# A change to a kernel

A Trainium2 kernel in Tile. Each change is traced through the code before it is run; then its result is given, and at the end why.

## The inputs

From the reference program:

~~~python
D_MODEL = 2048
BATCH = 1
SEQ = 256
DEPTH = 1
HEAD_DIM = 128
ATTN_WIDTH = D_MODEL // 2
N_ATTN_HEADS = ATTN_WIDTH // HEAD_DIM
CONV_WIDTH = D_MODEL - ATTN_WIDTH
CONV_K = 3
IN_WIDTH = 3 * ATTN_WIDTH + 3 * CONV_WIDTH
D_FF = ((8 * D_MODEL // 3 + 255) // 256) * 256
N_MOD = 9
Q_BLOCK = 128
FFN_RES = 0.5
EPS = 1e-6
kernel_name = "hymba_stickbreak_shortconv_macaron_adaln"
_drawn_inputs = setup_inputs
def setup_inputs(seed: int = 0) -> dict:
    key = jax.random.key(seed)
    ks = jax.random.split(key, 13)
    f32 = jnp.float32
    def nrm(k, shape, scale):
        return jax.random.normal(k, shape, f32) * scale
    return {
        "x": nrm(ks[0], (BATCH, SEQ, D_MODEL), 1.0),
        "c": nrm(ks[1], (BATCH, D_MODEL), 1.0),
        "w_ada": nrm(ks[2], (DEPTH, D_MODEL, N_MOD * D_MODEL), 0.5 * D_MODEL ** -0.5),
        "b_ada": nrm(ks[3], (DEPTH, N_MOD * D_MODEL), 0.02),
        "w1_gu": nrm(ks[4], (DEPTH, D_MODEL, 2 * D_FF), D_MODEL ** -0.5),
        "w1_down": nrm(ks[5], (DEPTH, D_FF, D_MODEL), D_FF ** -0.5),
        "w_in": nrm(ks[6], (DEPTH, D_MODEL, IN_WIDTH), D_MODEL ** -0.5),
        "q_norm_w": 1.0 + nrm(ks[7], (DEPTH, HEAD_DIM), 0.02),
        "k_norm_w": 1.0 + nrm(ks[8], (DEPTH, HEAD_DIM), 0.02),
        "conv_w": nrm(ks[9], (DEPTH, CONV_K, CONV_WIDTH), CONV_K ** -0.5),
        "w_out": nrm(ks[10], (DEPTH, D_MODEL, D_MODEL), D_MODEL ** -0.5),
        "w2_gu": nrm(ks[11], (DEPTH, D_MODEL, 2 * D_FF), D_MODEL ** -0.5),
        "w2_down": nrm(ks[12], (DEPTH, D_FF, D_MODEL), D_FF ** -0.5),
    }
def setup_inputs(seed=0):
    import zlib
    import numpy as np
    out = dict(_drawn_inputs(seed))
    spreads = {}
    factors = {'q_norm_w': 28.813, 'k_norm_w': 25.244}
    for name, (base, spread) in spreads.items():
        noise = np.random.default_rng([zlib.crc32(name.encode()), seed]).standard_normal(out[name].shape)
        drawn = base * np.exp(spread * noise) if base else spread * noise
        out[name] = __import__('jax').numpy.asarray(drawn.astype(out[name].dtype))
    for name, factor in factors.items():
        out[name] = (out[name] * factor).astype(out[name].dtype)
    return out
~~~

## The kernel

This version passes the check below.

~~~python
import math
from collections import deque
from contextlib import ExitStack
import concourse.bass as bass
import concourse.tile as tile
from concourse import mybir
from concourse._compat import with_exitstack
from concourse.masks import make_identity
F32 = mybir.dt.float32
F32R = mybir.dt.float32r
AF = mybir.ActivationFunctionType
ALU = mybir.AluOpType
AX = mybir.AxisListType
P = 128
T = 256
D = 2048
KD = D // P
FF = 5632
H = 8
HD = 128
AW = 1024
EPS = 1e-6
NEG = -1.0e30
NRAW = 5
AHEAD = 4
NT2 = 6
W0, W1, W2, W3, W4 = 1.0, 0.5, 1.0, 1.0, 0.0
CUT = -1
GO = 6
ATT0 = 4
QP = 4
ST = 2
DB, DQ, DS, DL, DT = 1, 1, 0, 0, 0
OUT = 3
LAG = 0
CB = 2
CW = CB * P
PE_KS = (3, 7, 11)
KEEP = 2
LAST = (0, 1, 4, 5, 2, 3, 6, 7, 10, 8, 9)
SET_A = (0, 1, 2, 3, 10)
SET_B = (4, 5, 6, 7, 8, 9)
GROUPS = ((0, 6), (6, 11))
class Kern:
    def __init__(self, ctx, tc, x, c, w_ada, b_ada, w1_gu, w1_down, w_in, q_norm_w, k_norm_w,
                 conv_w, w_out, w2_gu, w2_down, out):
        self.tc, self.nc = tc, tc.nc
        self.x, self.c, self.out = x[0], c, out[0]
        self.w_ada, self.b_ada = w_ada[0], b_ada
        self.w1_gu, self.w1_down, self.w2_gu, self.w2_down = w1_gu[0], w1_down[0], w2_gu[0], w2_down[0]
        self.w_in, self.w_out = w_in[0], w_out[0]
        self.qn_w, self.kn_w, self.conv_w = q_norm_w, k_norm_w, conv_w[0]
        pool = lambda name, bufs, **kw: ctx.enter_context(tc.tile_pool(name=name, bufs=bufs, **kw))
        self.const = pool("const", 1)
        self.big = pool("big", 6)
        self.rawp = pool("rawp", NRAW)
        self.hip = pool("hip", AHEAD + 1)
        self.lop = pool("lop", AHEAD + 1)
        self.adap = pool("adap", 1)
        self.ev = pool("ev", 2)
        self.t2 = pool("t2", NT2)
        self.small = pool("small", 2)
        self.psA = pool("psA", 6, space=bass.MemoryType.PSUM)
        self.psM = pool("psM", 2, space=bass.MemoryType.PSUM)
        self.n = 0
        self.later = deque()
        self.soft = deque()
        self.have = set()
    def nm(self, s):
        self.n += 1
        return f"{s}_{self.n}"
    def tmp(self):
        return self.t2.tile([P, 520], F32, tag="t2", name=self.nm("t2"))
    def misc(self):
        return self.psM.tile([P, 512], F32, tag="m", name=self.nm("m"))
    def acc(self):
        return [self.psA.tile([P, 512], F32, tag="acc", name=self.nm("acc")) for _ in range(2)]
    def bigt(self, dt=F32R):
        return self.big.tile([P, 4, 2, T], dt, tag="big", name=self.nm("big"))
    def tiny(self, w=8, tag="tiny"):
        return self.small.tile([P, w], F32, tag=f"{tag}{w}", name=self.nm(tag))
    def constants(self):
        nc = self.nc
        self.ident = self.const.tile([P, P], F32, name="ident")
        make_identity(nc, self.ident)
        self.ones = self.const.tile([P, P], F32, name="ones")
        nc.vector.memset(self.ones, 1.0)
        self.epsb = self.const.tile([P, 1], F32, name="epsb")
        nc.vector.memset(self.epsb, EPS)
        self.later_keys = self.const.tile([P, P], F32, name="later_keys")
        nc.gpsimd.memset(self.later_keys, 1.0)
        nc.gpsimd.affine_select(out=self.later_keys, in_=self.later_keys, compare_op=ALU.is_gt, fill=0.0,
                                base=0, pattern=[[-1, P]], channel_multiplier=1)
        self.causal = self.const.tile([P, 384], F32, name="causal")
        nc.gpsimd.memset(self.causal, 0.0)
        for o in (0, 256):
            nc.gpsimd.affine_select(out=self.causal[:, o:o + P], in_=self.causal[:, o:o + P], compare_op=ALU.is_gt,
                                    fill=NEG, base=0, pattern=[[1, P]], channel_multiplier=-1)
        self.quad = self.const.tile([P, P], F32, name="quad")
        nc.vector.tensor_add(self.quad[:, 0:32], self.ident[:, 0:32], self.ident[:, 32:64])
        for q in (2, 3):
            nc.vector.tensor_add(self.quad[:, 0:32], self.quad[:, 0:32], self.ident[:, 32 * q:32 * q + 32])
        for q in (1, 2, 3):
            nc.vector.tensor_copy(self.quad[:, 32 * q:32 * q + 32], self.quad[:, 0:32])
    def vectors(self):
        nc = self.nc
        crow = self.tmp()
        nc.scalar.dma_start(crow[0:16, 0:P], self.c.rearrange("o (j p) -> (o j) p", p=P))
        self.load_x()
        nc.scalar.preload_act_table(AF.Silu)
        ps = self.misc()
        nc.tensor.transpose(ps[:, 0:16], crow[0:16, 0:P], self.ident[0:16, 0:16])
        self.cact = self.const.tile([P, 16], F32, name="cact")
        nc.scalar.activation(self.cact, ps[:, 0:16], AF.Silu)
        rows = self.tmp()
        b = self.b_ada.rearrange("o (j p) -> (o j) p", p=P)
        self.row_loads = [(rows[:, 0:P], b[0:P]), (rows[0:16, P:2 * P], b[P:144]),
                          (rows[16:40, P:2 * P], self.conv_w.rearrange("k (j p) -> (k j) p", p=P)),
                          (rows[40:41, P:2 * P], self.qn_w), (rows[41:42, P:2 * P], self.kn_w)]
        self.rows = rows
        vec = self.const.tile([P, 170], F32, name="vec")
        self.b_lo, self.b_hi = vec[:, 42:170], vec[:, 0:16]
        self.convw = vec[:, 16:40].rearrange("p (k j) -> p k j", j=8)
        self.qw, self.kw = vec[:, 40:41], vec[:, 41:42]
        self.kws = self.const.tile([P, 1], F32, name="kws")
        self.vec = vec
        self.mod = self.const.tile([P, 144], F32, name="mod")
    def more_vectors(self):
        nc, rows, vec = self.nc, self.rows, self.vec
        ps = self.misc()
        nc.tensor.transpose(ps[:, 0:42], rows[0:42, P:2 * P], self.ident[0:42, 0:42])
        nc.tensor.transpose(ps[:, P:2 * P], rows[:, 0:P], self.ident)
        nc.scalar.copy(vec[:, 42:170], ps[:, P:2 * P])
        nc.scalar.copy(vec[:, 0:42], ps[:, 0:42])
        nc.scalar.mul(self.kws, self.kw, 1.0 / math.sqrt(HD))
    def ada_step(self, acc, w, k):
        nc = self.nc
        if k == 0:
            nc.vector.tensor_scalar_mul(acc, w, self.cact[:, 0:1])
        else:
            nc.vector.scalar_tensor_tensor(acc, w, self.cact[:, k:k + 1], acc, op0=ALU.mult, op1=ALU.add)
    def ada_half(self, sec, half):
        st = {}
        nc = self.nc
        def alloc():
            return self.adap.tile([P, 1024], F32, tag="ada", name=self.nm("ada"))
        def done(acc):
            st["val"] = self.small.tile([P, 32], F32, tag="val", name=self.nm("val"))
            def fold(q):
                tr = self.tmp()
                nc.vector.transpose(tr[:, 0:512], acc[:, 512 * q:512 * (q + 1)])
                nc.vector.reduce_sum(st["val"][:, 16 * q:16 * (q + 1)],
                                     tr[:, 0:512].rearrange("p (b e) -> p b e", e=32), axis=AX.X)
                if q == 1:
                    self.at(QP, pe)
                    self.at(QP + 1, finish)
            return [lambda: fold(0), lambda: fold(1)]
        def pe():
            st["ps"] = self.misc()
            nc.tensor.matmul(st["ps"][:, 0:32], self.quad, st["val"], start=True, stop=True)
        def finish():
            ps = st["ps"][:, 0:32].rearrange("p (j q) -> p q j", q=4)
            cs = slice(16 * sec + 8 * half, 16 * sec + 8 * half + 8)
            o, b = self.mod[:, cs], (self.b_lo[:, cs] if sec < 8 else self.b_hi[:, 8 * half:8 * half + 8])
            for q in range(4):
                r = slice(32 * q, 32 * q + 32)
                nc.vector.tensor_add(o[r], ps[r, q, :], b[r])
            self.ada_post(o, ("", "scale", "" if sec == 5 else "half")[sec % 3])
            self.have.add((sec, half))
        def make(r):
            def fn(raw):
                raw = raw.rearrange("p a b -> p (a b)").rearrange("p (a b) -> p a b", a=2)
                if r == 0:
                    st["acc"] = alloc()
                for a in range(2):
                    self.soft.append(lambda a=a: self.ada_step(st["acc"], raw[:, a, :], 2 * r + a))
                if r == 7:
                    self.soft.extend(done(st["acc"]))
            return fn
        c0 = sec * D + 1024 * half
        def parts(r):
            return lambda raw: [(raw.rearrange("p a b -> p (a b)").rearrange("p (a b) -> p a b", a=2),
                                 self.w_ada[256 * r:256 * (r + 1), c0:c0 + 1024].rearrange("(k p) c -> p k c", p=P))]
        return [dict(kind="ada", fn=make(r), parts=parts(r)) for r in range(8)]
    def ada_chunk(self, ch):
        nc = self.nc
        st = {}
        direct = PE_KS if ch == 0 else ()
        def on_pe(w, one, first, last):
            for j in range(4):
                nc.tensor.matmul(st["ps"][:, j:j + 1], w[:, j * P:(j + 1) * P], one, start=first and j == 0,
                                 stop=last and j == 3, skip_group_check=True)
        def make(r):
            def fn(raw):
                if r == 0:
                    if ch == 0:
                        self.ada_acc = self.adap.tile([P, 2, 512], F32, tag="ada", name=self.nm("ada"))
                    st["acc"] = self.ada_acc[:, ch % 2, :]
                for a in range(4):
                    k = 4 * r + a
                    if k not in direct:
                        self.soft.append(lambda a=a, k=k: self.ada_step(st["acc"], raw[:, a, :], k))
                for k in range(4 * r, 4 * r + 4):
                    if k in direct:
                        if k == direct[0]:
                            st["ps"] = self.misc()
                        on_pe(raw[:, k % 4, :], self.cact[:, k:k + 1], k == direct[0], False)
            return fn
        def parts(r):
            return lambda raw: [(raw[:, :, CW * s:CW * (s + 1)],
                                 self.w_ada[512 * r:512 * (r + 1), D * s + CW * ch:D * s + CW * (ch + 1)].rearrange("(k p) c -> p k c", p=P))
                                for s in range(2)] + (self.row_loads if ch == 0 and r == 0 else [])
        ents = [dict(kind="ada", fn=make(r), now=True, parts=parts(r)) for r in range(4)]
        def end():
            while self.soft:
                self.soft.popleft()()
            if not direct:
                st["ps"] = self.misc()
            on_pe(st["acc"], self.ones[:, 0:1], not direct, True)
            a, b = CB * ch, CB * ch + CB
            nc.vector.scalar_tensor_tensor(self.mod[:, 16 + a:16 + b], st["ps"][:, CB:2 * CB], 1.0, self.b_lo[:, 16 + a:16 + b],
                                           op0=ALU.add, op1=ALU.add)
            nc.vector.tensor_add(self.mod[:, a:b], st["ps"][:, 0:CB], self.b_lo[:, a:b])
            self.shifted(a, self.scaled(a))
        return ents, end
    def want(self, sec, half):
        while (sec, half) not in self.have and (self.soft or self.later):
            self.ease(len(self.soft))
            self.flush()
        assert (sec, half) in self.have, (sec, half)
    def ada_post(self, o, post):
        nc = self.nc
        if post == "scale":
            nc.vector.tensor_scalar_add(o, o, 1.0)
        elif post == "half":
            nc.vector.tensor_scalar_mul(o, o, 0.5)
    def weights(self, w, r0, c0, cons):
        return dict(kind="w", ap=w[r0:r0 + 512, c0:c0 + 512].rearrange("(k p) c -> p k c", p=P), cons=cons)
    def at(self, delay, fn):
        self.later.append([delay, fn])
    def flush(self):
        while self.later:
            first = min(e[0] for e in self.later)
            due = [e for e in self.later if e[0] == first]
            self.later = deque(e for e in self.later if e[0] > first)
            for e in due:
                e[1]()
    def ease(self, n):
        for _ in range(min(len(self.soft), max(1, n))):
            self.soft.popleft()()
    def tick(self):
        due = [e for e in self.later if e[0] <= 0]
        self.later = deque(e for e in self.later if e[0] > 0)
        for e in self.later:
            e[0] -= 1
        for e in due:
            e[1]()
    def run(self, entries):
        nc = self.nc
        pend = deque()
        raws = deque()
        loads = [e for e in entries if e["kind"] != "call"]
        issued = done = 0
        def issue():
            nonlocal issued
            while issued < min(len(loads), done + NRAW):
                raw = self.rawp.tile([P, 4, 512], F32, tag="raw", name=self.nm("raw"))
                e = loads[issued]
                for part, ap in e["parts"](raw) if "parts" in e else [(raw, e["ap"])]:
                    nc.sync.dma_start(part, ap)
                raws.append(raw)
                issued += 1
        def consume():
            cons, h, hi, lo = pend.popleft()
            cons(h, hi, lo)
            self.tick()
        issue()
        for e in entries:
            if e["kind"] == "call":
                while len(pend) > e.get("keep", len(pend)):
                    consume()
                e["fn"]()
                continue
            issue()
            raw = raws.popleft()
            done += 1
            if e["kind"] == "ada":
                e["fn"](raw)
                if e.get("now"):
                    while len(self.soft) > LAG:
                        self.soft.popleft()()
                continue
            def high(h, raw=raw):
                hi = self.hip.tile([P, 2, 512], F32R, tag="hi", name=self.nm("hi"))
                nc.scalar.copy(hi, raw[:, 2 * h:2 * h + 2, :])
                return hi
            def prepare(h, e=e, raw=raw, hi=None):
                hi = hi or high(h)
                lo = self.lop.tile([P, 2, 512], F32R, tag="lo", name=self.nm("lo"))
                nc.vector.tensor_sub(lo, raw[:, 2 * h:2 * h + 2, :], hi.bitcast(F32))
                pend.append((e["cons"], h, hi, lo))
            if "between" in e:
                his = [high(h) for h in range(2)]
                e["between"]()
                for h in range(2):
                    prepare(h, hi=his[h])
                continue
            if e.get("fresh"):
                self.high, self.prepare = high, prepare
                while pend and pend[0][0] is not e["cons"]:
                    consume()
                self.norm_rest()
                continue
            for h in range(2):
                prepare(h)
                self.ease(len(self.soft) - 8)
                if len(pend) > AHEAD:
                    consume()
                self.ease(1)
        while pend:
            consume()
        self.flush()
    def mm_T(self, accs, hi, lo, rhs, first, last, pairs=(0, 1)):
        nc = self.nc
        for pr in pairs:
            for i in range(2):
                for kk in range(2):
                    cs = slice((2 * pr + i) * P, (2 * pr + i + 1) * P)
                    o = accs[pr][i]
                    nc.tensor.matmul(o, hi[:, kk, cs], rhs[kk].rearrange("p a t -> p (a t)"),
                                     start=first and kk == 0, stop=False)
                    nc.tensor.matmul(o[:, 0:T], lo[:, kk, cs], rhs[kk][:, 0, :],
                                     start=False, stop=last and kk == 1)
    def mm_D(self, acc, hi, lo, rhs, first, last, i):
        nc = self.nc
        cs = slice((2 + i) * P, (3 + i) * P)
        o = acc[i][:, 0:T]
        for kk in range(2):
            nc.tensor.matmul(o, hi[:, kk, cs], rhs[kk][:, 0, :], start=first and kk == 0, stop=False)
            nc.tensor.matmul(o, hi[:, kk, cs], rhs[kk][:, 1, :], start=False, stop=False)
            nc.tensor.matmul(o, lo[:, kk, cs], rhs[kk][:, 0, :], start=False, stop=last and kk == 1)
    def group_T(self, w, rows, c0, rhs_of, finish, finish_one=None):
        state = {}
        out = []
        nu = len(rows)
        def make(u):
            def cons(h, hi, lo):
                first, last = u == 0 and h == 0, u == nu - 1 and h == 1
                rhs = [rhs_of(4 * u + 2 * h + kk) for kk in range(2)]
                if first:
                    state["accs"] = [self.acc(), self.acc()]
                accs = state["accs"]
                if u < nu - 1 and finish_one:
                    self.mm_T(accs, hi, lo, rhs, first, False, (0,))
                    for i in range(2):
                        self.mm_D(accs[1], hi, lo, rhs, first, False, i)
                elif u < nu - 1:
                    self.mm_T(accs, hi, lo, rhs, first, False)
                elif h == 0:
                    self.mm_T(accs, hi, lo, rhs, first, False, (0,))
                    state["held"] = (accs, hi, lo, rhs, first, False, (1,))
                else:
                    self.mm_T(accs, hi, lo, rhs, False, True, (0,))
                    finish(0, accs[0])
                    if finish_one:
                        for i in range(2):
                            self.mm_D(accs[1], *state["held"][1:-1], i)
                            self.mm_D(accs[1], hi, lo, rhs, False, True, i)
                        for i in range(2):
                            finish_one(i, accs[1][i][:, 0:T])
                    else:
                        self.mm_T(*state["held"])
                        self.mm_T(accs, hi, lo, rhs, False, True, (1,))
                        finish(1, accs[1])
            return cons
        for u in range(nu):
            out.append(self.weights(w, rows[u], c0, make(u)))
        return out
    def evacuate(self, acc):
        c = self.ev.tile([P, 2, 512], F32, tag="ev", name=self.nm("ev"))
        for i in range(2):
            self.nc.scalar.copy(c[:, i, :], acc[i])
        return c
    def half_sum(self, acc, out):
        c = self.evacuate(acc)
        self.nc.vector.tensor_add(out, c[:, :, 0:T], c[:, :, T:2 * T])
    def split(self, dst, src):
        nc = self.nc
        nc.scalar.copy(dst[:, :, 0, :], src)
        nc.vector.tensor_sub(dst[:, :, 1, :], src, dst[:, :, 0, :].bitcast(F32))
    def mm_N(self, acc, hi, lo, h, first, last):
        nc = self.nc
        for tt in range(2):
            ts = slice(tt * P, (tt + 1) * P)
            for kk in range(2):
                nc.tensor.matmul(acc[tt], h[kk][:, 0, ts], hi[:, kk, :], start=first and kk == 0, stop=False, skip_group_check=True)
                nc.tensor.matmul(acc[tt], h[kk][:, 0, ts], lo[:, kk, :], start=False, stop=False, skip_group_check=True)
                nc.tensor.matmul(acc[tt], h[kk][:, 1, ts], hi[:, kk, :], start=False, stop=last and kk == 1,
                                 skip_group_check=True)
    def flip_split(self, dst, src):
        nc = self.nc
        for pr in range(2):
            ps = self.misc()
            for i in range(2):
                for tt in range(2):
                    nc.tensor.transpose(ps[:, i * T + tt * P:i * T + (tt + 1) * P],
                                        src[tt][:, (2 * pr + i) * P:(2 * pr + i + 1) * P], self.ident)
            self.split(dst[:, 2 * pr:2 * pr + 2], ps.rearrange("p (i t) -> p i t", i=2))
    def rsqrt(self, y, v, x, scale, t):
        nc = self.nc
        nc.scalar.activation(y, x, AF.Ln, bias=self.epsb, scale=scale)
        nc.scalar.activation(y, y, AF.Exp, scale=-0.5)
        def rest():
            nc.vector.tensor_scalar(v, x, scale, EPS, op0=ALU.mult, op1=ALU.add)
            nc.vector.tensor_mul(t, y, y)
            nc.vector.scalar_tensor_tensor(t, t, -0.5, v, op0=ALU.mult, op1=ALU.mult)
            nc.vector.scalar_tensor_tensor(y, t, 1.5, y, op0=ALU.add, op1=ALU.mult)
        return rest
    def table(self):
        self.nc.scalar.preload_act_table_set("natural_log_exp_and_others")
    def norm_end(self, sec):
        self.rrow = self.ssq
        self.hS = self.const.tile([P, KD, 2, T], F32R, tag="hS", name=self.nm("hS"))
        self.h_done, self.h_sec = 0, sec
        nc = self.nc
        s, y = self.tmp(), self.rrow
        v, t = s[:, 0:T], s[:, T:2 * T]
        nc.scalar.activation(y, self.ss[:, 0:T], AF.Ln, bias=self.epsb, scale=1.0 / D)
        nc.scalar.activation(y, y, AF.Exp, scale=-0.5)
        nc.scalar.activation(t, y, AF.Square)
        def norm_rest():
            for u in (sec, sec + 1):
                self.want(u, 0)
            nc.vector.tensor_scalar(v, self.ss[:, 0:T], 1.0 / D, EPS, op0=ALU.mult, op1=ALU.add)
            xn = self.tmp()[:, 0:512].rearrange("p (i t) -> p i t", i=2)
            sc = self.mod[:, 16 * (sec + 1):16 * (sec + 1) + 2]
            nc.vector.scalar_tensor_tensor(xn[:, 0, :], self.xT[:, 0, :], sc[:, 0:1], y, op0=ALU.mult, op1=ALU.mult)
            nc.vector.scalar_tensor_tensor(t, t, -0.5, v, op0=ALU.mult, op1=ALU.mult)
            nc.vector.scalar_tensor_tensor(xn[:, 0, :], t, 1.5, xn[:, 0, :], op0=ALU.add, op1=ALU.mult)
            nc.vector.scalar_tensor_tensor(y, t, 1.5, y, op0=ALU.add, op1=ALU.mult)
            nc.vector.scalar_tensor_tensor(xn[:, 1, :], self.xT[:, 1, :], sc[:, 1:2], y, op0=ALU.mult, op1=ALU.mult)
            self.shifted(0, xn)
            self.h_done = 2
            self.prepare(1)
            self.need_h(4)
        self.norm_rest = norm_rest
    def scaled(self, k):
        nc = self.nc
        xn = self.tmp()[:, 0:512].rearrange("p (i t) -> p i t", i=2)
        for i in range(2):
            sc = self.mod[:, 16 * (self.h_sec + 1) + k + i:16 * (self.h_sec + 1) + k + i + 1]
            nc.vector.scalar_tensor_tensor(xn[:, i, :], self.xT[:, k + i, :], sc, self.rrow, op0=ALU.mult, op1=ALU.mult)
        return xn
    def shifted(self, k, xn):
        nc = self.nc
        for i in range(2):
            sh = self.mod[:, 16 * self.h_sec + k + i:16 * self.h_sec + k + i + 1]
            nc.scalar.activation(self.hS[:, k + i, 0, :], xn[:, i, :], AF.Identity, bias=sh)
        for i in range(2):
            sh = self.mod[:, 16 * self.h_sec + k + i:16 * self.h_sec + k + i + 1]
            nc.vector.scalar_tensor_tensor(self.hS[:, k + i, 1, :], xn[:, i, :], sh, self.hS[:, k + i, 0, :].bitcast(F32),
                                           op0=ALU.add, op1=ALU.subtract)
    def need_h(self, upto):
        while self.h_sec and self.h_done < min(upto, KD):
            for sec in (self.h_sec, self.h_sec + 1):
                self.want(sec, self.h_done // 8)
            self.shifted(self.h_done, self.scaled(self.h_done))
            self.h_done += 2
    def load_x(self):
        nc = self.nc
        self.xT = self.const.tile([P, KD, T], F32, name="xT")
        xs = []
        for tt in range(2):
            xt = self.bigt(F32).rearrange("p a b t -> p (a b t)")
            nc.sync.dma_start(xt, self.x[tt * P:(tt + 1) * P, :])
            xs.append(xt)
        self.xs = xs
    def first_norm(self):
        nc = self.nc
        self.table()
        self.ssx = self.tiny(4, "ssx")
        sq = self.bigt(F32).rearrange("p a b t -> p (a b t)")
        for i in range(4):
            part = sq[:, 1024 * (i % 2):1024 * (i % 2 + 1)]
            nc.scalar.activation(part, self.xs[i // 2][:, 1024 * (i % 2):1024 * (i % 2 + 1)], AF.Square)
            nc.vector.reduce_sum(self.ssx[:, i:i + 1], part, axis=AX.X)
        def flip(ks, tiles):
            for tt in range(2):
                for k, ps in zip(ks, tiles):
                    for i in range(2):
                        nc.tensor.transpose(ps[:, i * T + tt * P:i * T + (tt + 1) * P],
                                            self.xs[tt][:, (k + i) * P:(k + i + 1) * P], self.ident)
            for k, ps in zip(ks, tiles):
                nc.scalar.copy(self.xT[:, k:k + 2, :], ps.rearrange("p (i t) -> p i t", i=2))
        flip(range(0, 12, 2), self.acc() + self.acc() + self.acc())
        flip(range(12, 16, 2), self.acc())
        self.hS = self.const.tile([P, KD, 2, T], F32R, tag="hS", name=self.nm("hS"))
        self.h_sec = 0
    def first_rows(self):
        nc = self.nc
        r, t = self.tiny(2, "nr"), self.tiny(6, "nt")
        pairs = self.ssx.rearrange("p (t i) -> p t i", i=2)
        nc.vector.tensor_add(t[:, 4:6], pairs[:, :, 0], pairs[:, :, 1])
        rest = self.rsqrt(r, t[:, 0:2], t[:, 4:6], 1.0 / D, t[:, 2:4])
        def rows():
            rest()
            self.rrow = self.const.tile([P, T], F32, tag="ssq", name="rrow")
            dg = self.tmp()
            ps = self.misc()
            for tt in range(2):
                nc.vector.tensor_scalar_mul(dg[:, tt * P:(tt + 1) * P], self.ident, r[:, tt:tt + 1])
            nc.tensor.matmul(ps[:, 0:T], self.ones, dg[:, 0:T], start=True, stop=True)
            nc.scalar.copy(self.rrow, ps[:, 0:T])
        return rows
    def residual(self, d0, acc, gate):
        c = self.evacuate(acc)
        for h in range(2):
            for i in range(2):
                self.residual_one(d0 + i, c[:, i, h * T:(h + 1) * T], gate)
    def residual_one(self, d, src, gate):
        self.want(gate, d // 8)
        xd = self.xT[:, d, :]
        self.nc.vector.scalar_tensor_tensor(xd, src, self.mod[:, 16 * gate + d:16 * gate + d + 1], xd, op0=ALU.mult, op1=ALU.add)
    def after_residual(self, d0):
        nc = self.nc
        if d0 == 0:
            self.ssq = self.const.tile([P, T], F32, tag="ssq", name=self.nm("ssq"))
            self.table()
        sq = self.tmp()[:, 0:512].rearrange("p (i t) -> p i t", i=2)
        ssq = self.ssq
        def square():
            nc.scalar.activation(sq, self.xT[:, d0:d0 + 2, :], AF.Square)
            if d0 < KD - 4:
                self.at(0, add)
        def add():
            if d0 == 0:
                nc.vector.tensor_add(ssq, sq[:, 0, :], sq[:, 1, :])
            else:
                for i in range(2):
                    nc.vector.tensor_add(ssq, ssq, sq[:, i, :])
        if d0 == KD - 4:
            self.sq = sq
            self.hi0 = self.high(0)
        self.at(DQ, square)
    def after_last(self, i, next_sec):
        nc = self.nc
        if i == 0:
            self.flush()
            self.ss = self.misc()
            nc.tensor.matmul(self.ss[:, 0:T], self.ones, self.ssq, start=True, stop=False)
            for j in range(2):
                nc.tensor.matmul(self.ss[:, 0:T], self.ones, self.sq[:, j, :], start=False, stop=False)
            self.sq = self.tmp()[:, 0:512].rearrange("p (i t) -> p i t", i=2)
        nc.scalar.activation(self.sq[:, i, :], self.xT[:, KD - 2 + i, :], AF.Square)
        nc.tensor.matmul(self.ss[:, 0:T], self.ones, self.sq[:, i, :], start=False, stop=i == 1)
        if i == 1:
            self.prepare(0, hi=self.hi0)
            self.norm_end(next_sec)
    def ffn(self, w_gu, w_down, gate, done, done_last, first):
        nc = self.nc
        rows = [512 * u for u in range(4)]
        act, sil = {}, {}
        def fin_gate(cg):
            def fin(acc):
                sil[cg] = [self.tmp()[:, 0:512] for _ in range(2)]
                for tt in range(2):
                    nc.scalar.activation(sil[cg][tt], acc[tt], AF.Silu)
            return fin
        def fin_up(cg):
            def fin(acc):
                act[cg] = self.bigt()
                for tt in range(2):
                    nc.vector.tensor_mul(sil[cg][tt], acc[tt], sil[cg][tt])
                self.at(ST, lambda: self.flip_split(act[cg], sil[cg]))
            return fin
        rhs = lambda k: self.hS[:, k]
        def col(n):
            return (FF if n % 2 else 0) + 512 * (n // 2)
        def wide_fin(n):
            return (fin_up if n % 2 else fin_gate)(n // 2)
        out = [[], [], [], []]
        if first:
            nfull = len(SET_A) + len(SET_B)
            wins = self.windows(w_gu, col, lambda n: wide_fin(n))
            out[0], out[3] = wins[:-1], wins[-1]
        else:
            nfull = 3
            cols = [self.group_N(w_gu, col(n), wide_fin(n), n == 0) for n in range(nfull)]
            out[3] = [cols[n][u] for u in range(4) for n in range(nfull)]
        for gi, (a, b) in enumerate(GROUPS):
            gu, down = [], []
            for cg in range(a, b):
                if 2 * cg >= nfull:
                    gu += self.group_N(w_gu, 512 * cg, fin_gate(cg))
                if 2 * cg + 1 >= nfull:
                    gu += self.group_N(w_gu, FF + 512 * cg, fin_up(cg))
            for dg in range(4):
                last = gi == len(GROUPS) - 1
                def fin(pr, acc, dg=dg, last=last):
                    d0 = 4 * dg + 2 * pr
                    self.residual(d0, acc, gate)
                    if last:
                        done(d0)
                def fin_one(i, src):
                    self.residual_one(KD - 2 + i, src, gate)
                    done_last(i)
                down += self.group_T(w_down, [512 * cg for cg in range(a, b)], 512 * dg,
                                     lambda k, a=a: act[a + k // 4][:, k % 4], fin, fin_one if last and dg == 3 else None)
            out += [gu, down]
        return out
    def windows(self, w, col, fin_of):
        nc = self.nc
        order = [n for n in LAST if n]
        kept = {}
        visits = []
        last_win = KD // CB - 1
        st = {}
        def slot(n):
            i = order.index(n)
            return st["slots"][i // 2][:, i % 2]
        def begin():
            st["slots"] = [self.bigt(F32).rearrange("p a b t -> p (a b t)").rearrange("p (m a c) -> p m a c", m=2, a=2)
                           for _ in range((len(order) + 1) // 2)]
            st["home"] = self.acc()
            st["free"] = deque([self.acc(), self.acc()])
            for i in range(2):
                open_(i)
        def open_(i):
            if i >= len(visits):
                return
            n, k0, _ = visits[i]
            st["acc", i] = st["free"].popleft()
            if k0:
                for pr in range(2):
                    nc.scalar.copy(st["acc", i][pr], slot(n)[:, pr, :])
        def visit(n, k0, k1):
            i = None
            if n:
                i = len(visits)
                visits.append((n, k0, k1))
            def half(k, hi, lo):
                if "home" not in st:
                    begin()
                if i is None:
                    acc = st["home"]
                else:
                    acc = st["acc", i]
                self.mm_N(acc, hi, lo, [self.hS[:, k + kk] for kk in range(2)], k == 0, k + 2 == k1)
                if k + 2 == k1:
                    if k1 == KD:
                        fin_of(n)(acc)
                    elif n:
                        for pr in range(2):
                            nc.scalar.copy(slot(n)[:, pr, :], acc[pr])
                    if n or k1 == KD:
                        st["free"].append(acc)
                    if n:
                        open_(i + 2)
            return half
        def four(n, k0):
            half = visit(n, k0, k0 + 4)
            return dict(kind="w", ap=w[P * k0:P * (k0 + 4), col(n):col(n) + 512].rearrange("(k p) c -> p k c", p=P),
                        cons=lambda h, hi, lo: half(k0 + 2 * h, hi, lo))
        def two(ns, k0):
            halves = [visit(n, k0, k0 + 2) for n in ns]
            return dict(kind="w", parts=lambda raw: [(raw[:, 2 * i:2 * i + 2, :],
                                                      w[P * k0:P * (k0 + 2), col(n):col(n) + 512].rearrange("(k p) c -> p k c", p=P))
                                                     for i, n in enumerate(ns)],
                        cons=lambda h, hi, lo: halves[h](k0, hi, lo))
        pairs = [SET_B[i:i + 2] for i in range(0, len(SET_B), 2)]
        wins = []
        for i in range(last_win):
            if i == 0:
                wins.append([two(p, 0) for p in pairs])
            elif i % 2:
                wins.append([four(n, 2 * i - 2) for n in SET_A])
            else:
                wins.append([four(n, 2 * i - 2) for n in SET_B])
        final = []
        for n in LAST:
            if n in SET_A:
                final.append(four(n, KD - 4))
            elif n % 2 == 0:
                final.append(two((n, n + 1), KD - 2))
        wins.append(final)
        return wins
    def store(self, d0):
        nc = self.nc
        def go():
            o = self.tmp()[:, 0:512].rearrange("p (tt c) -> p tt c", tt=2)
            for tt in range(2):
                ps = self.misc()
                for i in range(2):
                    nc.tensor.transpose(ps[:, i * P:(i + 1) * P], self.xT[:, d0 + i, tt * P:(tt + 1) * P], self.ident)
                if tt == 0:
                    nc.scalar.copy(o[:, tt, :], ps[:, 0:T])
                else:
                    nc.vector.tensor_copy(o[:, tt, :], ps[:, 0:T])
            nc.sync.dma_start(self.out[:, d0 * P:(d0 + 2) * P].rearrange("(tt p) c -> p tt c", p=P), o)
        if d0 == KD - 2:
            self.flush()
            go()
        else:
            self.at(OUT + d0 // 2 % 2, go)
    def group_N(self, w, c0, finish, wide=False):
        state = {}
        def make(u):
            def cons(h, hi, lo):
                first, last = u == 0 and h == 0, u == 3 and h == 1
                if wide:
                    self.need_h(4 * u + 6 + 2 * h)
                if first:
                    state["acc"] = self.acc()
                self.mm_N(state["acc"], hi, lo, [self.hS[:, 4 * u + 2 * h + kk] for kk in range(2)], first, last)
                if last:
                    finish(state["acc"])
            return cons
        return [self.weights(w, 512 * u, c0, make(u)) for u in range(4)]
    def mixer(self):
        nc = self.nc
        self.hooks = deque()
        st = {"mix": {}}
        def heads(dst, gain, hg):
            def finish(acc):
                if hg == 0 and dst == "q":
                    st["q"], st["k"], st["v"], st["att"] = (self.bigt(F32).rearrange("p a b t -> p (a b) t") for _ in range(4))
                ss, v, t8 = self.tiny(8, "hss"), self.tiny(8, "hv"), self.tiny(8, "ht")
                r = self.tiny(8, "hr")
                for tt in range(2):
                    sq = self.tmp()
                    nc.scalar.activation(sq[:, 0:512], acc[tt], AF.Square)
                    nc.vector.reduce_sum(ss[:, 4 * tt:4 * tt + 4], sq[:, 0:512].rearrange("p (h d) -> p h d", d=HD), axis=AX.X)
                qn = []
                def scale():
                    for tt in range(2):
                        t = self.tmp()[:, 0:512].rearrange("p (h d) -> p h d", d=HD)
                        for i in range(4):
                            nc.scalar.activation(t[:, i, :], acc[tt][:, i * HD:(i + 1) * HD], AF.Copy,
                                                 scale=r[:, 4 * tt + i:4 * tt + i + 1])
                        qn.append(t)
                def go():
                    for hp, ps in enumerate(self.acc()):
                        for i in range(2):
                            for tt in range(2):
                                nc.tensor.transpose(ps[:, i * T + tt * P:i * T + (tt + 1) * P], qn[tt][:, 2 * hp + i, :], self.ident)
                        nc.scalar.activation(st[dst][:, 4 * hg + 2 * hp:4 * hg + 2 * hp + 2, :],
                                             ps.rearrange("p (i t) -> p i t", i=2), AF.Copy, scale=gain)
                self.at(0, lambda: self.rsqrt(r, v, ss, 1.0 / HD, t8)())
                self.at(1, scale)
                self.at(GO, go)
            return finish
        def values(hg):
            def finish(acc):
                v = st["v"].rearrange("p a t -> p (a t)").rearrange("p (tt c) -> p tt c", tt=2)
                for tt in range(2):
                    nc.scalar.copy(v[:, tt, 512 * hg:512 * (hg + 1)], acc[tt])
                if hg == 0:
                    st["vv"] = v
                self.attention(st, list(range(4 * hg, 4 * hg + 4)))
            return finish
        def conv(j):
            cst = {}
            def fin_c(pr, acc):
                t = self.tmp()
                cst["c", pr] = t[:, 0:512].rearrange("p (i t) -> p i t", i=2)
                self.half_sum(acc, cst["c", pr])
            def fin_u(pr, acc):
                s = self.tmp()
                s3 = s[:, 0:512].rearrange("p (i t) -> p i t", i=2)
                self.half_sum(acc, s3)
                g = self.tmp()[:, 0:516].rearrange("p (i t) -> p i t", i=2)
                nc.vector.memset(g[:, :, 0:2], 0.0)
                nc.vector.tensor_mul(g[:, :, 2:258], s3, cst["c", pr])
                y = self.tmp()[:, 0:512].rearrange("p (i t) -> p i t", i=2)
                for i in range(2):
                    b = 4 * j + 2 * pr + i
                    nc.vector.tensor_scalar_mul(y[:, i, :], g[:, i, 0:T], self.convw[:, 0, b:b + 1])
                    for k in (1, 2):
                        nc.vector.scalar_tensor_tensor(y[:, i, :], g[:, i, k:k + T], self.convw[:, k, b:b + 1], y[:, i, :],
                                                       op0=ALU.mult, op1=ALU.add)
                cst["y", pr] = y
            def fin_b(pr, acc):
                if pr == 0:
                    st["mix"][2 + j] = self.bigt()
                s = self.tmp()
                s3 = s[:, 0:512].rearrange("p (i t) -> p i t", i=2)
                self.half_sum(acc, s3)
                nc.vector.tensor_mul(s3, s3, cst["y", pr])
                self.at(DB, lambda: self.split(st["mix"][2 + j][:, 2 * pr:2 * pr + 2], s3))
            rows = [512 * u for u in range(4)]
            rhs = lambda k: self.hS[:, k]
            c = 512 * j
            return (self.group_T(self.w_in, rows, 4 * AW + c, rhs, fin_c)
                    + self.group_T(self.w_in, rows, 5 * AW + c, rhs, fin_u)
                    + self.group_T(self.w_in, rows, 3 * AW + c, rhs, fin_b))
        first = [self.group_N(self.w_in, c, f, c == 0) for c, f in
                 ((0, heads("q", self.qw, 0)), (AW, heads("k", self.kws, 0)), (2 * AW, values(0)))]
        ents = [e for u in range(4) for e in (first[0][u], first[1][u], first[2][u])]
        ents += self.group_N(self.w_in, 512, heads("q", self.qw, 1))
        ents += self.group_N(self.w_in, AW + 512, heads("k", self.kws, 1))
        ents += self.group_N(self.w_in, 2 * AW + 512, values(1))
        for j in range(2):
            ents += conv(j)
        for dg in range(4):
            def fin(pr, acc, dg=dg):
                d0 = 4 * dg + 2 * pr
                self.residual(d0, acc, 5)
                self.after_residual(d0)
            def fin_one(i, src):
                self.residual_one(KD - 2 + i, src, 5)
                self.after_last(i, 6)
            ents += self.group_T(self.w_out, [512 * m for m in range(4)], 512 * dg,
                                 lambda k: st["mix"][k // 4][:, k % 4], fin, fin_one if dg == 3 else None)
        return ents
    def attention(self, st, heads):
        nc = self.nc
        S = {}
        def scores(h):
            ps = self.misc()
            q, k = st["q"][:, h, :], st["k"][:, h, :]
            nc.tensor.matmul(ps[:, 0:T], k[:, 0:P], q, start=True, stop=True)
            nc.tensor.matmul(ps[:, T:384], k[:, P:T], q[:, P:T], start=True, stop=True)
            att = st["att"].rearrange("p a t -> p (a t)")
            z, sp = (att[:, 384 * i:384 * (i + 1)] for i in (h % 3, 3 + h % 2))
            e = self.tmp()[:, 0:384]
            nc.vector.tensor_add(z, ps[:, 0:384], self.causal)
            S[h] = (z, sp)
            def exps():
                nc.scalar.activation(e, z, AF.Abs)
                nc.scalar.activation(e, e, AF.Exp, scale=-1.0)
                nc.scalar.activation(e, e, AF.Ln, bias=1.0)
                self.at(DL, logs)
            def logs():
                nc.vector.scalar_tensor_tensor(sp, z, 0.0, e, op0=ALU.max, op1=ALU.add)
                nc.vector.scalar_tensor_tensor(z, z, 0.0, e, op0=ALU.min, op1=ALU.subtract)
            self.at(DS, exps)
        def tail(h):
            z, sp = S[h]
            ps = self.misc()
            nc.tensor.matmul(ps[:, 0:384], self.later_keys, sp, start=True, stop=False)
            nc.tensor.matmul(ps[:, P:T], self.ones, sp[:, T:384], start=False, stop=True)
            nc.vector.tensor_sub(z, z, ps[:, 0:384])
            self.at(DT, lambda: nc.scalar.activation(z, z, AF.Exp))
        def values(h):
            a, _ = S[h]
            ps = self.misc()
            v = st["vv"]
            nc.tensor.matmul(ps[:, 0:T], v[:, 0, h * HD:(h + 1) * HD], a[:, 0:T], start=True, stop=False)
            nc.tensor.matmul(ps[:, P:T], v[:, 1, h * HD:(h + 1) * HD], a[:, T:384], start=False, stop=True)
            m = h // 4
            if m not in st["mix"]:
                st["mix"][m] = self.bigt()
            dst = st["mix"][m][:, h % 4]
            nc.scalar.copy(dst[:, 0, :], ps[:, 0:T])
            nc.vector.tensor_sub(dst[:, 1, :], ps[:, 0:T], dst[:, 0, :].bitcast(F32))
        order = ((scores, 0), (scores, 1), (tail, 0), (scores, 2), (tail, 1), (values, 0), (scores, 3), (tail, 2),
                 (values, 1), (tail, 3), (values, 2), (values, 3))
        for n, (stage, i) in enumerate(order):
            self.at(ATT0 + 8 * n // 5, lambda stage=stage, h=heads[i]: stage(h))
def spread(main, extra, weights):
    w = [x for n, x in weights for _ in range(n)]
    total, seen, out, e = sum(w), 0.0, [], 0
    for i, m in enumerate(main):
        seen += w[i] if i < len(w) else 0
        out.append(m)
        while e < len(extra) and (e + 0.5) * total <= seen * len(extra):
            out.append(extra[e])
            e += 1
    assert e == len(extra)
    return out
def mix_in(main, extra):
    n, m = len(main), len(extra)
    at = sorted([((2 * i + 1) / (2 * n), 0, i) for i in range(n)] + [((2 * i + 1) / (2 * m), 1, i) for i in range(m)])
    return [(main, extra)[w][i] for _, w, i in at]
def start(k, wins):
    def call(fn, **kw):
        return dict(kind="call", fn=fn, **kw)
    chunks = [k.ada_chunk(ch) for ch in range(KD // CB)]
    c0 = chunks[0][0]
    wins[0][0]["between"] = chunks[0][1]
    st = {}
    ents = ([call(k.more_vectors), c0[0], call(lambda: st.update(rows=k.first_rows())), c0[1], call(lambda: st["rows"]())]
            + c0[2:] + [wins[0][0]])
    for i, win in enumerate(wins):
        ents += mix_in(win[1:] if i == 0 else win, chunks[i + 1][0]) + [call(chunks[i + 1][1], keep=KEEP)]
    return ents
@with_exitstack
def build(ctx: ExitStack, tc: tile.TileContext, *args):
    ctx.enter_context(tc.manual_schedule())
    k = Kern(ctx, tc, *args)
    k.constants()
    k.vectors()
    k.first_norm()
    f1 = k.ffn(k.w1_gu, k.w1_down, 2, k.after_residual, lambda i: k.after_last(i, 3), True)
    mix = k.mixer()
    f2 = k.ffn(k.w2_gu, k.w2_down, 8, k.store, lambda i: k.store(KD - 2) if i else None, False)
    ents = start(k, f1[0])
    def ada(*parts):
        return [e for sec, half in parts for e in k.ada_half(sec, half)]
    tail = len(f1[3])
    main = [e for part in f1[3:] + [mix] + f2[3:] for e in part]
    n = sum(len(part) for part in f1[3:])
    cut = n + len(mix) + CUT
    main[n]["fresh"] = main[n + len(mix)]["fresh"] = True
    ents += spread(main[:cut], ada((2, 0), (2, 1), (3, 0), (4, 0), (3, 1), (4, 1), (5, 0), (5, 1), (6, 0), (7, 0), (6, 1), (7, 1)),
                   ((tail, W0), (n - tail, 1.0), (12, W1), (36, W2), (16 + CUT, W3)))
    ents += spread(main[cut:], ada((8, 0), (8, 1)), ((12, W4), (36, 1.0)))
    k.run(ents)
_INS = ["x", "c", "w_ada", "b_ada", "w1_gu", "w1_down", "w_in", "q_norm_w", "k_norm_w", "conv_w", "w_out",
        "w2_gu", "w2_down"]
_OUTS = [((1, T, D), "float32")]
def kernel(**inputs):
    import numpy as _np
    import concourse.bacc as _bacc
    import concourse.tile as _tile
    from concourse import mybir as _mybir
    from concourse.bass_utils import run_bass_kernel_spmd as _run
    nc = _bacc.Bacc("TRN2", target_bir_lowering=False, num_devices=1)
    arrays, args = {}, []
    for name in _INS:
        a = _np.ascontiguousarray(inputs[name])
        arrays[f"in_{name}_dram"] = a
        args.append(nc.dram_tensor(f"in_{name}_dram", a.shape, _mybir.dt.from_np(a.dtype), kind="ExternalInput").ap())
    for i, (shape, dtype) in enumerate(_OUTS):
        dt = _mybir.dt.from_np(_np.dtype(dtype))
        args.append(nc.dram_tensor(f"out_{i}_dram", shape, dt, kind="ExternalOutput").ap())
    with _tile.TileContext(nc) as tc:
        build(tc, *args)
    r = _run(nc, [arrays], core_ids=[0])
    got = tuple(r.results[0][f"out_{i}_dram"] for i in range(len(_OUTS)))
    return got[0]
~~~

## The check

Each version is built for the chip and then run in the instruction-level simulator with its race detector on. The run must end, and the outputs must be finite and agree with the reference within bounds. A version can fail by a data race, a semaphore race, a deadlock, NaN or inf, wrong values, a read of memory that it has not written, or a refusal by the build. The simulator fills memory that was never written with NaN and refuses most reads of bytes that still belong to an earlier tile. Tile gives a tile its slot at its first write; tiles of one tag take their slots in the order in which the code first writes them, while other ready work may be reordered; a deadlock over slots is found when the kernel is built.

## Change 1, to the kernel above

~~~diff
--- before.py
+++ after.py
@@ -29,7 +29,7 @@
 GO = 6
 ATT0 = 4
 QP = 4
-ST = 2
+SX, SA = 1, 7
 DB, DQ, DS, DL, DT = 1, 1, 0, 0, 0
 OUT = 3
 LAG = 0
@@ -58,6 +58,7 @@
         self.lop = pool("lop", AHEAD + 1)
         self.adap = pool("adap", 1)
         self.ev = pool("ev", 2)
+        self.exp = pool("exp", 2)
         self.t2 = pool("t2", NT2)
         self.small = pool("small", 2)
         self.psA = pool("psA", 6, space=bass.MemoryType.PSUM)
@@ -559,19 +560,44 @@
     def ffn(self, w_gu, w_down, gate, done, done_last, first):
         nc = self.nc
         rows = [512 * u for u in range(4)]
-        act, sil = {}, {}
+        act, sil, inflight = {}, {}, deque()
+        def by_quad(src):
+            return src.rearrange("p (k c j) -> p c k j", k=4, c=4)
+        def quads(t):
+            return t.rearrange("p (c k j) -> p c k j", k=4, c=4)
         def fin_gate(cg):
             def fin(acc):
                 sil[cg] = [self.tmp()[:, 0:512] for _ in range(2)]
                 for tt in range(2):
-                    nc.scalar.activation(sil[cg][tt], acc[tt], AF.Silu)
+                    nc.scalar.activation(quads(sil[cg][tt]), by_quad(acc[tt]), AF.Silu)
             return fin
         def fin_up(cg):
             def fin(acc):
-                act[cg] = self.bigt()
+                while len(inflight) > 1:
+                    inflight.popleft()()
+                tr = self.ev.tile([P, 2, 512], F32, tag="ev", name=self.nm("ev"))
+                ex = self.exp.tile([P, 2, 512], F32, tag="ex", name=self.nm("ex"))
                 for tt in range(2):
-                    nc.vector.tensor_mul(sil[cg][tt], acc[tt], sil[cg][tt])
-                self.at(ST, lambda: self.flip_split(act[cg], sil[cg]))
+                    nc.vector.tensor_mul(quads(sil[cg][tt]), by_quad(acc[tt]), quads(sil[cg][tt]))
+                    nc.vector.transpose(tr[:, tt, :], sil[cg][tt])
+                def exchange():
+                    for a in range(4):
+                        for c in range(4):
+                            nc.sync.dma_start(ex[32 * c:32 * c + 32, :, P * a:P * (a + 1)],
+                                              tr[32 * a:32 * a + 32, :, P * c:P * (c + 1)])
+                def parts():
+                    act[cg] = self.bigt()
+                    src = ex.rearrange("p tt (a k j) -> p k (tt a) j", a=4, k=4)
+                    hi, lo = (act[cg][:, :, i, :].rearrange("p k (ta j) -> p k ta j", j=32) for i in range(2))
+                    nc.scalar.copy(hi, src)
+                    nc.vector.tensor_sub(lo, src, hi.bitcast(F32))
+                def due():
+                    if parts in inflight:
+                        inflight.remove(parts)
+                        parts()
+                self.at(SX, exchange)
+                inflight.append(parts)
+                self.at(SA, due)
             return fin
         rhs = lambda k: self.hS[:, k]
         def col(n):
@@ -915,7 +941,7 @@
     import concourse.tile as _tile
     from concourse import mybir as _mybir
     from concourse.bass_utils import run_bass_kernel_spmd as _run
-    nc = _bacc.Bacc("TRN2", target_bir_lowering=False, num_devices=1)
+    nc = _bacc.Bacc("TRN2", target_bir_lowering=False, num_devices=1, dynamic_dma_scratch_size=1024)
     arrays, args = {}, []
     for name in _INS:
         a = _np.ascontiguousarray(inputs[name])
~~~

### Trace

1. The hunks, in diff order.
 - Constants: `ST` goes; `SX, SA = 1, 7` arrive.
 - Pools: `self.exp`, 2 buffers.
 - `ffn`: the gate and up results are written in permuted column order. `fin_up` takes a `tr` tile (tag `ev`) and an `ex` tile (tag `ex`), transposes on VectorE, queues 16 sync DMAs in `exchange`, and splits into `act[cg]` in `parts`. The PE transposes and their two `misc()` PSUM tiles per group are gone.
 - Launcher: `dynamic_dma_scratch_size=1024`.

2. Leftover names. `ST` was used only in `self.at(ST, ...)`, which is removed. `flip_split` has no remaining caller, and `split` still serves `fin_b`.

3. SBUF space, bytes per partition.
 - Const: 512+512+4+512+1536+512+64+680+4+576+16384+32768+1024 = 55088.
 - big 6x8192 = 49152; rawp 5x8192 = 40960; hip and lop 2x20480 = 40960; adap 4096; ev 8192; t2 6x2080 = 12480; small about 700.
 - The old total is about 211630, plus small rounding. The Trainium skill's SBUF page leaves 229376 − 16384, about 208 KiB, so it fitted narrowly.
 - With `ex` (2x4096) the total is about 219800, above that. If the new argument sizes the scratch per partition, the limit becomes about 229376 − 1024 = 228352, and the total fits with about 8 KiB to spare.
 - Does anything need the larger scratch? The skill's DMA page ties the ring to DMAs issued from GpSimd. Every DMA here is `nc.sync` or `nc.scalar`. Closed, subject to the argument's meaning.

4. Index mapping.
 - `by_quad` reads source column 128k+32c+j; `quads` writes it at 128c+32k+j.
 - The VectorE transpose works on 32x32 blocks. With token 32a+i, `tr[32a+j, tt, 128c+32k+i]` holds feature 128k+32c+j.
 - `exchange` copies `tr[32a.., 128c..]` to `ex[32c.., 128a..]`, so `ex[32c+j, tt, 128a+32k+i]` is feature 128k+32c+j, token 128tt+32a+i.
 - `parts` views `ex` as p, k, (tt a), j and writes `act[p, k, i, 32*ta+j]`, with ta = 4tt+a. Token 32(4tt+a)+i = 128tt+32a+i.
 - Example: k=2, c=1, j=5, tt=1, a=3, i=7 is feature 293, token 231. It lands at partition 37, block 2, column 231. Feature 293 = 256+37. Correct.

5. Are the views legal? (tt a) merges stride 512 count 2 with stride 128 count 4, and 4x128 = 512, so one stride of 128 and count 8 exists. Every operand has at most three free dims. The `tensor_mul` has one PSUM input and one SBUF input. The fp32 `nc.vector.transpose` over [128, 512] has the shape already used in `fold`. The new compute operands in SBUF all start at partition 0. The DMAs take partitions from dim 0 alone (32 rows), and both sides have shape [32, 2, 128].

6. Coverage of `ex`. Blocks (a, c) over 4x4 cover four partition groups by four column groups for both tt, each once. No byte stays unwritten and no two DMAs overlap. `act` is fully written by hi and lo.

7. Can `parts` be emitted before `exchange`? A callback with delay d set inside `cons` fires on tick d+1, counting that consume's own tick. So `exchange` fires one consume later and `due` seven later.
 - In the last window the entries are 0, 1, (4,5), 2, 3, (6,7), 10, (8,9), two consumes each. `fin_up` falls at consumes 4 (cg0), 6 (cg2), 10 (cg1), 12 (cg3), 16 (cg4).
 - At 10, `inflight` is [0,2], so parts 0 is forced; its exchange was at 5.
 - At 12, parts 2 is forced; exchange at 7.
 - At 16, parts 1 is forced, its natural time being 17; exchange at 11.
 - The later `due` finds its `parts` gone and does nothing. `flush` runs the smaller delays first, so order holds there too. Closed.

8. Slots. For `ex`, the third exchange (consume 11) follows parts 0 (consume 10), which frees the first slot. For `tr`, the third transpose (consume 10) follows exchange 0 (consume 5). `evacuate` shares tag `ev`, but the first down finish is the twelfth consume after the last `fin_up` of a group (tenth in the second), long after that exchange. Each wait points at earlier emitted work.

9. `big` slots in the last window. `windows` holds five tiles paired (1,4), (5,2), (3,6), (7,10), (8,9). `open_` reads each two visits ahead. Act 0 takes the sixth slot. The next, at consume 12, needs pair (1,4), already read; the following ones need (5,2), (3,6), (7,10) and (8,9), opened in time. Acts are first written later than before, so more is free. Six acts for group 0 fill six slots. Act 6 is written after all of group 0's down reads.

10. Is `act[cg]` in the dict when down reads it? cg 5 ends at consume 0; `parts` runs after consume 7 of down. Unit 5 is read at consumes 11 and 12. In the second group act 10 is unit 4, consumes 9 and 10. Both are later than 7, so no KeyError and no unwritten read.

11. Sync-queue cycle. `exchange` sits on the queue behind raw loads. A raw load may wait for a slot whose last readers are `ada_step` lambdas still in `soft`. If those came on VectorE after `parts`, a deadlock would follow.
 - Each prepared half pops at least two of `soft`: `ease(len(self.soft) - 8)` pops at least one and `ease(1)` one more.
 - From `exchange` to `parts` there are at least five consumes, so about ten pops in FIFO order.
 - An ada entry adds two steps. About 96 ada entries are spread over some 170 main entries, each of which pops up to four. `soft` therefore stays at a few items. The steps that the earlier loads need are emitted before `parts`.
 - During the windows `LAG = 0` drains `soft` at once. No cycle.

12. `t2`: `sil` is last read by the transpose in `fin_up`, earlier than the former flip, so pressure falls. PSUM `m` use falls as well. `acc` is read by ScalarE for gates and VectorE for ups, the same tile and engines as before.

13. Ordering of transfers. The skill's DMA page says that DMAs on one queue do not complete in order. The reader of `ex` needs all 16 complete. The ScalarE copy reads the whole tile, and Tile tracks each write to it, so it waits on each; `tensor_sub` does likewise and also waits for hi. The reuse of `tr` waits on the DMA reads as accessors.

14. Numerics. VectorE transposition and DMA move fp32 unchanged, and the hi/lo split is the same arithmetic as `split`. Values should match.

15. Weighing. No fault was found. The riskiest new access is the read of `ex` in `parts` when forced early; `self.at(SX, exchange)`, with at least four consumes between an `up` exchange and the forcing `fin_up`, closes it. Residual doubt sits with the scratch argument's meaning and the (tt a) regrouping. The forecast is that it passes.

Verdict before the run: it passes the check (chance of passing: 83 in 100).

### Result

The version passed the check. It also gave the right result on a Trainium2 chip.

## Why change 1 passed

A near version deadlocked:

~~~text
DeadlockException: Deadlock detected!
Tile ev_292_2044 (needed by I-2104, InstDMACopy from kernel.py::582) is waiting for a slot of tag 'ev' of pool 'ev' (bufs=2); all of that tag's slots are held by ev_291_2043, ev_301_2096.
If the tiles on a line above must be live at the same time, raise bufs= for their tag or give some of them another tag.
  line 944, in kernel: with _tile.TileContext(nc) as tc:
~~~

From that version to this one:

~~~diff
--- before.py
+++ after.py
@@ -30,5 +30,5 @@
 ATT0 = 4
 QP = 4
-SX, SA = 2, 7
+SX, SA = 1, 7
 DB, DQ, DS, DL, DT = 1, 1, 0, 0, 0
 OUT = 3
@@ -59,4 +59,5 @@
         self.adap = pool("adap", 1)
         self.ev = pool("ev", 2)
+        self.exp = pool("exp", 2)
         self.t2 = pool("t2", NT2)
         self.small = pool("small", 2)
@@ -560,5 +561,5 @@
         nc = self.nc
         rows = [512 * u for u in range(4)]
-        act, sil = {}, {}
+        act, sil, inflight = {}, {}, deque()
         def by_quad(src):
             return src.rearrange("p (k c j) -> p c k j", k=4, c=4)
@@ -573,5 +574,8 @@
         def fin_up(cg):
             def fin(acc):
-                tr, ex = (self.ev.tile([P, 2, 512], F32, tag="ev", name=self.nm("ev")) for _ in range(2))
+                while len(inflight) > 1:
+                    inflight.popleft()()
+                tr = self.ev.tile([P, 2, 512], F32, tag="ev", name=self.nm("ev"))
+                ex = self.exp.tile([P, 2, 512], F32, tag="ex", name=self.nm("ex"))
                 for tt in range(2):
                     nc.vector.tensor_mul(quads(sil[cg][tt]), by_quad(acc[tt]), quads(sil[cg][tt]))
@@ -588,6 +592,11 @@
                     nc.scalar.copy(hi, src)
                     nc.vector.tensor_sub(lo, src, hi.bitcast(F32))
+                def due():
+                    if parts in inflight:
+                        inflight.remove(parts)
+                        parts()
                 self.at(SX, exchange)
-                self.at(SA, parts)
+                inflight.append(parts)
+                self.at(SA, due)
             return fin
         rhs = lambda k: self.hS[:, k]
@@ -933,5 +942,5 @@
     from concourse import mybir as _mybir
     from concourse.bass_utils import run_bass_kernel_spmd as _run
-    nc = _bacc.Bacc("TRN2", target_bir_lowering=False, num_devices=1)
+    nc = _bacc.Bacc("TRN2", target_bir_lowering=False, num_devices=1, dynamic_dma_scratch_size=1024)
     arrays, args = {}, []
     for name in _INS:
~~~

The easiest break is over slots: the 16 DMAs in `exchange` hold a `tr` slot until they have read it, and they cannot run until `ex` has one.

In the near version both came from tag `ev` with two buffers. `SX = 2` ran `exchange` in the tick after the second following consume. In the last window, the `fin_up` calls for cg0 and cg2 are two consumes apart (4 and 6), so the second transpose wrote its `tr` first. The message fits: ev_292, wanted by a DMA copy, is `ex`; ev_291 is its own `tr`; ev_301 is likely the next `tr`. Which groups they belong to is likely cg0 and cg2. Nothing could free a slot.

Here `ex` has `self.exp = pool("exp", 2)`, so two `tr` tiles cannot block it. `SX = 1` also puts exchanges at consumes 5, 7 and 11. `while len(inflight) > 1` forces parts 0 at 10, before the third exchange writes `ex`. The third `tr`, at 10, finds cg0's already exchanged. Whether any one of these edits alone would suffice is not run.

The rule is from the task's statement of Tile: a slot is given at first write, and one tag's tiles follow code order. The extra 8192 bytes fit beside the smaller scratch.

The trace in hindsight. Step 8 decided it, with step 7's consume numbers; both recount correctly. Step 11 has false words. "some 170 main entries" should be 159 before the cut (96 + 64 − 1). "Each prepared half pops at least two" fails for the `between` and `fresh` entries, which skip `ease`. "each of which pops up to four" is also wrong: four is the usual minimum while `soft` holds enough, and `ease(len(self.soft) - 8)` can pop more. "An ada entry adds two steps" omits the two folds at `r == 7`. "During the windows `LAG = 0` drains `soft` at once" does not hold for the last window, the only one with exchanges: its ada entries come from `ada_half`, which sets no `now`, so only `ease` (or `want`) pops their steps. Its no-cycle conclusion stands with the result. Step 3 rested on a guess about the scratch argument; the accepted build, with about 219800 bytes against about 208 KiB, supports it. The result also settles the `(tt a)` regrouping.

To carry over. When a delayed transfer connects two tiles, list the first writes of each tag in code order across the two closest calls, and check that the transfer's destination can get a slot before later sources fill them all.
